# A change to a kernel

A Trainium2 kernel in raw Bass. Each change is traced through the code before it is run; then its result is given, and at the end why.

## The inputs

From the reference program:

~~~python
D_MODEL = 1024
BATCH = 1
SEQ = 256
DEPTH = 2
N_META = 16
A_HEADS = 8
A_HEAD_DIM = 64
KV_LATENT = 128
IDX_HEADS = 8
IDX_DIM = 64
TOPK_MAX = 256
Q_BLOCK = 128
R_HEADS = 4
R_QK_DIM = 64
R_V_DIM = 128
R_CHUNK = 128
ROPE_BASE = 10000.0
N_EXPERTS = 64
N_GROUPS = 8
TOP_GROUPS = 4
TOP_K = 8
D_EXPERT = 256
D_SHARED = 256
ROUTE_SCALE = 2.5
MOE_BLOCK = 128
DN_ALPHA = (2 * DEPTH) ** 0.25
DN_BETA = (8 * DEPTH) ** -0.25
EPS = 1e-6
IN_COLS = (A_HEADS * A_HEAD_DIM, KV_LATENT, IDX_HEADS * IDX_DIM, IDX_DIM, IDX_HEADS,
           R_HEADS * R_QK_DIM, R_HEADS * R_QK_DIM, R_HEADS * R_V_DIM, R_HEADS * R_V_DIM)
D_IN = sum(IN_COLS)
SPLIT_POINTS = tuple(int(v) for v in np.cumsum(IN_COLS)[:-1])
V_COL_START = SPLIT_POINTS[6]
V_COL_END = SPLIT_POINTS[7]
MIX_WIDTH = A_HEADS * A_HEAD_DIM + R_HEADS * R_V_DIM
kernel_name = "hymba_dsa_retnet_deepnorm_moe"
_drawn_inputs = setup_inputs
def setup_inputs(seed: int = 0) -> dict:
    key = jax.random.key(seed)
    ks = jax.random.split(key, 24)
    L = DEPTH
    def nrm(k, shape, scale):
        return jax.random.normal(k, shape, jnp.float32) * scale
    x = nrm(ks[0], (BATCH, SEQ, D_MODEL), 1.0)
    meta_tokens = nrm(ks[1], (N_META, D_MODEL), 1.0)
    w_in = nrm(ks[2], (L, D_MODEL, D_IN), D_MODEL ** -0.5)
    w_in = w_in.at[:, :, V_COL_START:V_COL_END].multiply(DN_BETA)
    w_uk = nrm(ks[3], (L, A_HEADS, A_HEAD_DIM, KV_LATENT), KV_LATENT ** -0.5)
    w_uv = nrm(ks[4], (L, A_HEADS, KV_LATENT, A_HEAD_DIM), KV_LATENT ** -0.5 * DN_BETA)
    kv_norm_w = 1.0 + nrm(ks[5], (L, KV_LATENT), 0.02)
    ret_norm_w = 1.0 + nrm(ks[6], (L, R_HEADS * R_V_DIM), 0.02)
    w_o = nrm(ks[7], (L, MIX_WIDTH, D_MODEL), MIX_WIDTH ** -0.5 * DN_BETA)
    ln1_g = 1.0 + nrm(ks[8], (L, D_MODEL), 0.02)
    ln1_b = nrm(ks[9], (L, D_MODEL), 0.02)
    w_router = nrm(ks[10], (L, D_MODEL, N_EXPERTS), D_MODEL ** -0.5)
    router_bias = nrm(ks[11], (L, N_EXPERTS), 0.01)
    w_gate = nrm(ks[12], (L, N_EXPERTS, D_MODEL, D_EXPERT), D_MODEL ** -0.5)
    w_up = nrm(ks[13], (L, N_EXPERTS, D_MODEL, D_EXPERT), D_MODEL ** -0.5)
    w_down = nrm(ks[14], (L, N_EXPERTS, D_EXPERT, D_MODEL), D_EXPERT ** -0.5 * DN_BETA)
    ws_gate = nrm(ks[15], (L, D_MODEL, D_SHARED), D_MODEL ** -0.5)
    ws_up = nrm(ks[16], (L, D_MODEL, D_SHARED), D_MODEL ** -0.5)
    ws_down = nrm(ks[17], (L, D_SHARED, D_MODEL), D_SHARED ** -0.5 * DN_BETA)
    ln2_g = 1.0 + nrm(ks[18], (L, D_MODEL), 0.02)
    ln2_b = nrm(ks[19], (L, D_MODEL), 0.02)
    return {"x": x, "meta_tokens": meta_tokens, "w_in": w_in, "w_uk": w_uk, "w_uv": w_uv,
            "kv_norm_w": kv_norm_w, "ret_norm_w": ret_norm_w, "w_o": w_o,
            "ln1_g": ln1_g, "ln1_b": ln1_b, "w_router": w_router, "router_bias": router_bias,
            "w_gate": w_gate, "w_up": w_up, "w_down": w_down,
            "ws_gate": ws_gate, "ws_up": ws_up, "ws_down": ws_down,
            "ln2_g": ln2_g, "ln2_b": ln2_b}
def setup_inputs(seed=0):
    import zlib
    import numpy as np
    out = dict(_drawn_inputs(seed))
    spreads = {}
    factors = {'kv_norm_w': 8.0, 'ret_norm_w': 3.068}
    for name, (base, spread) in spreads.items():
        noise = np.random.default_rng([zlib.crc32(name.encode()), seed]).standard_normal(out[name].shape)
        drawn = base * np.exp(spread * noise) if base else spread * noise
        out[name] = __import__('jax').numpy.asarray(drawn.astype(out[name].dtype))
    for name, factor in factors.items():
        out[name] = (out[name] * factor).astype(out[name].dtype)
    return out
~~~

## The kernel

This version passes the check below. Parts that the changes do not touch are left out, as marked.

~~~python
from contextlib import ExitStack
import numpy as np
import concourse.bass as bass
from concourse import mybir
F32 = mybir.dt.float32
I32 = mybir.dt.int32
ALU = mybir.AluOpType
ACT = mybir.ActivationFunctionType
AX = mybir.AxisListType.X
D = 1024
SEQ = 256
DEPTH = 2
META = 16
T = META + SEQ
A_HEADS, A_DIM, LAT = 8, 64, 128
I_HEADS = 8
N_SEL = min(256, SEQ // 4)
R_HEADS, R_QK, R_V = 4, 64, 128
# ... lines 19 to 23 left out
KC = D // 128
CHUNKS = [(0, 16), (16, 128), (144, 128)]
KEYS = [16, 144, 272]
# ... lines 27 to 29 left out
PAIRS = E // 2
# ... lines 31 to 46 left out
IN_COLS = [(1736, 2248), None, (640, 1152), (0, 512), (1224, 1736), (2248, 2760)]
# ... lines 48 to 50 left out
FIRST = [0, META]
def tally(rows):
    at, tables = 0, []
# ... lines 54 to 62 left out
PROJ_ORDER = [["v1", "v2", "v0", "ki", "ckv", "qi0", "qi1", "qi2", "qi3", "qa0", "qa1", "qa2", "qa3",
               "qk1", "qk2", "qk0"] + with_meta(l, ["g1", "g2"], "g0") for l in range(DEPTH)]
ON_DVE = ("ki", "qi1", "qi3")
PROJ = tally(PROJ_ORDER)
PROJ_ACT = tally([[n for n in row if n not in ON_DVE] for row in PROJ_ORDER])
# ... lines 68 to 76 stand in the diff
              (0, 0): {0: (6,), 1: (4, 5), 2: (2, 3)}, (1, 0): {1: (4, 5), 2: (2, 3)}}
TURNED = dict(zip(EVENTS, tally([[(n, half) for n in TURN_ORDER[e] for half in range(1 if n == 0 else 2)] for e in EVENTS])))
FEATURE_ACT = dict(zip(EVENTS, tally([[n for n in TURN_ORDER[e] if n for _ in range(1 if e == "start" else 4)]
# ... lines 80 to 91 left out
SUM_BANKS = [(4,), (0, 1), (2, 3)]
EXTRA_SUMS = [EXTRA * len(row) for row in SUM_ORDER]
SCORED = [3, 5]
SHARED = tally([[1, 2] + ([0] if l == 0 else []) for l in range(DEPTH)])
RET_ORDER = [[1, 2, 0], [1, 2]]
RET = tally(RET_ORDER)
# ... lines 98 to 104 stand in the diff
        [(2, h) for h in range(8)] + [(1, h) for h in range(8)]]
JOB_BASE = [0, 17]
# ... lines 107 to 112 stand in the diff
TENTH_AT = 384
def shape_constants():
    p = np.arange(128)
    c = {"ident": np.eye(128), "ones": np.ones((128, 128)), "alpha": ALPHA * np.eye(128)}
# ... lines 117 to 119 left out
    for n, (t0, w) in enumerate(CHUNKS):
# ... lines 121 to 136 left out
def decoder_kernel(nc, a, out):
    ctx = ExitStack()
    with ctx:
        def sb(name, shape, dt=F32):
            return ctx.enter_context(nc.sbuf_tensor(name, shape, dt))
        def sem(name):
            return ctx.enter_context(nc.semaphore(name))
        def per_layer(name):
            return [sem(f"{name}_{l}") for l in range(DEPTH)]
        bank = [ctx.enter_context(nc.psum_tensor(f"bank{i}", [128, 512], F32)) for i in range(8)]
# ... lines 147 to 153 left out
        ROWS_AT, FEATURES_AT, REGION_AT, REGION = 0, 3 * D, 3 * D + KC * T, 15232
        SMALL_AT = REGION_AT + REGION
# ... lines 156 to 158 left out
        region = arena[:, REGION_AT:SMALL_AT]
        ln_par = sb("ln_par", [128, 2, D])
        const = sb("const", [128, N_CONST])
        wuk, wuv, wr, retn_w = [arena[:, SMALL_AT + j * 512:SMALL_AT + (j + 1) * 512] for j in range(4)]
        wuk = wuk.rearrange("p (j c) -> p j c", j=4)
        wuv = wuv.rearrange("p (h d) -> p h d", h=8)
# ... lines 165 to 176 left out
        neg_max = sb("neg_max", [128, 17])
        row_sum = sb("row_sum", [128, 17])
        row_inv = sb("row_inv", [128, 17])
# ... lines 180 to 187 left out
        mx = carve([("qa", 4 * T), ("qi", 4 * T), ("kw", T), ("kd", T), ("ckvF", T), ("spare", 1360), ("ckv", 3 * 128),
                    ("ckvT", T), ("wi", 24), ("rot", 3 * 512), ("logit", 4 * T), ("v", 3 * 512), ("gate", 3 * 512),
                    ("rl", 2 * T), ("qk", 4 * T), ("lat", 8 * T), ("mask", 416), ("work", T)])
        qaT = mx["qa"].rearrange("p (b t) -> p b t", t=T)
        qiT = mx["qi"].rearrange("p (b t) -> p b t", t=T)
        kwT, kdT, ckvF = mx["kw"], mx["kd"], mx["ckvF"]
        ckv = mx["ckv"].rearrange("p (c f) -> p c f", c=3)
        ckvT = mx["ckvT"]
        wi = mx["wi"].rearrange("p (c h) -> p c h", c=3)
        rot = mx["rot"].rearrange("p (c f) -> p c f", c=3)
        rot_a, rot_b = mx["qk"][:, 0:512], mx["qk"][:, 512:1024]
        v_tok = mx["v"].rearrange("p (c f) -> p c f", c=3)
        gate = mx["gate"].rearrange("p (c f) -> p c f", c=3)
# ... lines 201 to 215 stand in the diff
                    ("gates", 192), ("logitT", T), ("score", 192),
                    ("biased", 192), ("best2", 192), ("grp", 24),
                    ("gt", 192), ("eq", 192), ("rank", 24), ("picked", 192), ("chosen", 192), ("tmp", 192),
                    ("gsum", 3), ("ginv", 3), ("cmax", 1), ("hid0", 256), ("quads", 256)])
        mo.update({name: region[:, at:at + n] for name, at, n in
# ... lines 221 to 251 left out
        k, at = {}, 0
# ... lines 253 to 269 left out
        small_mix = sem("small_mix")
# ... lines 271 to 273 left out
        ln_par_in = sem("ln_par_in")
        ln_cols_in = sem("ln_cols_in")
# ... lines 276 to 283 stand in the diff
        ckv_rstd_ready = sem("ckv_rstd_ready")
        ckv_ready = sem("ckv_ready")
# ... lines 286 to 289 left out
        q0_ready = sem("q0_ready")
        index_done = sem("index_done")
        index_relu = sem("index_relu")
# ... lines 293 to 310 left out
        logits_done = sem("logits_done")
        logits_masked = sem("logits_masked")
        max_ready = sem("max_ready")
        exp_done = sem("exp_done")
        inv_ready = sem("inv_ready")
        prob_ready = sem("prob_ready")
        prob_turned = sem("prob_turned")
# ... lines 318 to 326 stand in the diff
        ln_var_ready = sem("ln_var_ready")
# ... lines 328 to 396 left out
        def meta_quads(b, cols, rows=META):
# ... lines 398 to 400 left out
        def _(sp):
            def load_in(l, s, k0=0, k1=KC, arrived=None):
                src = w_in_v[l:l + 1, :, k0:k1, IN_COLS[s][0]:IN_COLS[s][1]].rearrange("l p k n -> (l p) k n")
                sp.dma_start(in_slot(s)[:, k0:k1, :], src).then_inc(arrived or w_in_in[s], 16)
            def load_key(l):
                for c0, c1, at in KEY_PARTS:
                    src = w_in_v[l:l + 1, :, :, c0:c1].rearrange("l p k n -> (l p) k n")
                    sp.dma_start(in_slot(KEY)[:, :, at:at + c1 - c0], src).then_inc(w_in_in[KEY], 16)
            def load_out(l, n):
                src = w_o_v[l:l + 1, :, 4 * n:4 * n + 4, :].rearrange("l p k n -> (l p) k n")
                sp.dma_start(ring[:, 1 + n, :].rearrange("p (k n) -> p k n", k=4), src).then_inc(w_in_in[1 + n], 16)
            def load_part(l, p, at, part, freed=None, user=None):
# ... lines 413 to 416 left out
                src = (gate_v, up_v, down_v)[part][bass.ds(l * PAIRS + p, 1)].rearrange("o p e n -> (o p) e n")
                if s == TENTH:
                    for e in range(2):
                        sp.dma_start(slot(s)[e], src[:, e, :]).then_inc(slot_in[s], 16)
                else:
                    sp.dma_start(slot(s), src).then_inc(slot_in[s], 16)
            def load_tenth_half(l, e):
                src = gate_v[bass.ds(l * PAIRS + 3, 1)].rearrange("o p e n -> (o p) e n")
                sp.dma_start(slot(TENTH)[e], src[:, e, :]).then_inc(slot_in[TENTH], 16)
# ... lines 426 to 449 left out
            for l in range(DEPTH):
                sp.wait_ge(proj_done, PROJ[l]["v0"])
                load_part(l, 0, 0, 0)
                sp.wait_ge(proj_done, PROJ[l]["ckv"])
# ... lines 454 to 456 left out
                sp.wait_ge(proj_done, PROJ[l]["qa3"])
                load_part(l, 1, 1, 0)
                sp.wait_ge(proj_done, PROJ[l]["qk0"])
# ... lines 460 to 466 stand in the diff
                    load_tenth_half(l, 0)
# ... lines 468 to 524 left out
            for n, half, ready, value in ((1, 0, out_ready, 1), (1, 1, out_by_pool, 1), (2, 0, out_ready, 2), (2, 1, out_ready, 3)):
                cols = slice(half * 512, (half + 1) * 512)
                sp.wait_ge(ready, value)
                sp.dma_start(out_v[:, n - 1, cols], h_tok[:, n, cols]).then_inc(out_stored, 16)
            sp.wait_ge(out_stored, 64)
        @block.tensor
        def _(pe):
            ident = k["ident"]
            mm = pe.matmul
# ... lines 534 to 650 left out
            def layer(l):
                before = "start" if l == 0 else (l - 1, 1)
                lo = FIRST[l]
                def evacuated(name):
                    if name in ON_DVE:
                        pe.wait_ge(proj_dve, PROJ_DVE[l][name])
                    else:
                        pe.wait_ge(proj_act, PROJ_ACT[l][name])
# ... lines 659 to 715 left out
                def index_scores(n, first, h0=0, h1=I_HEADS):
                    t0, w = CHUNKS[n]
                    for h in range(h0, h1):
# ... lines 719 to 726 left out
                        elif m == 4:
                            evacuated("qi2")
                        elif m == 6:
                            evacuated("qi3")
                        if m >= 4:
                            pe.wait_ge(index_relu, l * 16 + m - 3)
                        r = 64 * (h % 2)
                        keys = kdT if h % 2 else kwT
# ... lines 735 to 790 stand in the diff
                        n = (1, 2, 0)[j]
                        t0, w = CHUNKS[n]
                        if n == 0:
                            pe.wait_ge(olat_ready, LATENT_BASE[l] + len(LATENT[l]) - 1)
                        elif j == 0:
                            pe.wait_ge(logits_masked, jb + len(jobs))
                        hold_here(pe, rot_ready, l * 3 + j + 1)
                        for c in range(4):
# ... lines 799 to 818 stand in the diff
                            earlier = {"qk0": "qk1", "g1": "qk2", "g2": "qk0", "g0": "g1"}
# ... lines 820 to 825 stand in the diff
                    last = mm(bank[RET_BANK[0]][32 * h:32 * h + 32, 0:T - lo], qkT[r:r + 64, 2 + c, 0:32], qkT[r:r + 64, c, lo:T],
                              start=True, stop=True)
                last.then_inc(ret_scores, 1)
                pe.wait_ge(prob_copied, jb + len(jobs))
                for c in range(2):
                    for q0, k0, at, w in ((16, 16, 0, 256), (144, 144, 256, 128)):
                        for e in range(2):
                            r, b = 64 * e, SCORE_BANK[2 * c + e]
# ... lines 834 to 849 stand in the diff
                    if n == 0:
                        for h in range(R_HEADS):
                            rows = slice(32 * h, 32 * h + 32)
                            last = mm(b[rows, 0:128], decayed0[rows, 0:32], v_tok[rows, 0, h * 128:(h + 1) * 128], start=True, stop=True)
# ... lines 854 to 876 left out
                def project_out(n, half, kks):
                    t0, w = CHUNKS[n]
                    for kk in kks:
                        wo = ring[:, 1 + kk // 4, :].rearrange("p (k n) -> p k n", k=4)
                        if n == 0:
                            for q, o in enumerate(meta_quads(OUT_BANKS[0][0], 256)):
                                last = mm(o, mixT[kk][:, 0:w], wo[:, kk % 4, q * 256:(q + 1) * 256],
                                          start=(kk == 0), stop=(kk == KC - 1))
                        else:
# ... lines 886 to 892 stand in the diff
                project_out(1, 0, range(4))
# ... lines 894 to 1046 left out
        def _(act):
            def copy(o, i, s):
                act.activation(o, i, ACT.Copy).then_inc(s, 1)
            def rows_to_features(event, n):
# ... lines 1051 to 1057 left out
                for kk in range(4):
                    act.activation(hT[:, kk, t0:t0 + w], b[:, kk * w:(kk + 1) * w], ACT.Identity,
                                   scale=ln_gT[:, ph, l, kk:kk + 1], bias=ln_bT[:, ph, l, kk:kk + 1]).then_inc(hT_act, 1)
# ... lines 1061 to 1108 left out
            for l in range(DEPTH):
                lo = FIRST[l]
                jobs, jb = JOBS[l], JOB_BASE[l]
                def proj(name):
                    act.wait_ge(proj_done, PROJ[l][name])
                    b = bank[PROJ_BANK[name]]
                    dst = {"v": v_tok, "qk": rot, "g": gate}.get(name[:-1])
                    if dst is not None:
                        n = int(name[-1])
                        if n:
                            last = act.activation(dst[:, n, :], b[:, :], ACT.Copy)
                        elif name == "g0":
                            last = act.activation(gate[:, 0, 0:R_V], b[:, 0:R_V], ACT.Copy)
                        elif name == "v0":
                            act.wait_ge(v_zero, l + 1)
                            for q, o in enumerate(meta_quads(PROJ_BANK[name], 128, 32)):
                                last = act.activation(v_tok[32 * q:32 * q + 32, 0, q * 128:(q + 1) * 128], o, ACT.Copy)
                        else:
                            for q, o in enumerate(meta_quads(PROJ_BANK[name], 128)):
                                last = act.activation(dst[0:META, 0, q * 128:(q + 1) * 128], o, ACT.Copy)
                        last.then_inc(proj_act, 1)
                    elif name == "ckv":
                        copy(ckvF, b[:, 0:T], proj_act)
                    else:
                        copy((qiT if name[:2] == "qi" else qaT)[:, int(name[-1]), lo:T], b[:, 0:T - lo], proj_act)
# ... lines 1134 to 1138 left out
                for n, (t0, w) in enumerate(CHUNKS):
                    if n or l:
                        act.wait_ge(ckv_ssq, l * 3 + n)
                    act.activation(rl[0:w, 0, 0:128], bank[7][0:w, n * 128:(n + 1) * 128], ACT.Square,
                                   accum_out=ssq[0:w, n:n + 1]).then_inc(ckv_ssq, 1)
                proj("qi2")
                act.wait_ge(ckv_ssq, l * 3 + 3)
                def relu(n, first, h0=0, h1=I_HEADS):
                    for h in range(h0, h1):
                        m = first + h
                        act.wait_ge(index_done, l * 16 + m + 1)
                        if m >= 2:
                            act.wait_ge(index_added, l * 16 + m - 1)
# ... lines 1152 to 1198 stand in the diff
                    if j == 0:
                        act.wait_ge(rot_ready, l * 3 + 3)
                    copy(qkT[:, :, t0:t0 + w], bank[ROT_BANK[n]][:, 0:4 * w].rearrange("p (c t) -> p c t", c=4), rot_copied)
                def gate_sigmoid(n):
                    w, cols = (CHUNKS[n][1], 4 * R_V) if n else (128, R_V)
                    if RET[l][n] > 1:
                        act.wait_ge(gate_mul, RET[l][n] - 1)
                    act.wait_ge(proj_act, PROJ_ACT[l][f"g{n}"])
# ... lines 1207 to 1215 stand in the diff
                    t0, w = CHUNKS[n]
                    act.wait_ge(ret_turned, RET[l][n])
                    turned = bank[RET_BANK[n]][:, 0:512 if n else 128].rearrange("p (c t) -> p c t", c=4)
                    copy(qkT[:, :, t0:t0 + w], turned[:, :, 0:w], ret_mix)
# ... lines 1220 to 1233 left out
                act.activation(mo["xg"][:, 0:2 * XG].rearrange("p (a b) -> p a b", b=128), k["ident"].unsqueeze(1).to_broadcast([128, XG // 64, 128]),
                               ACT.Copy, scale=0.0).then_inc(rows_clear, 1)
                def shared_gate(n):
# ... lines 1237 to 1239 left out
                    if n:
# ... lines 1241 to 1243 left out
                        act.activation(gate_up[n], bank[7 - n][:, :], ACT.Copy).then_inc(shared_sig, 1)
# ... lines 1245 to 1267 left out
                else:
                    act.wait_ge(ln_shift_ready, NORM[(l, 1)][1])
                    act.activation(xhat[1][:, 1, 512:D], bank[SUM_BANKS[1][1]][:, :], ACT.Identity, scale=ln_rstd[:, 1:2],
                                   bias=ln_shift[:, 1:2]).then_inc(xhat_act, 1)
        @block.vector
        def _(dve):
            steps = [0]
            def step(ins):
                steps[0] += 1
                ins.then_inc(dve_step, 1)
            def after_steps():
                dve.wait_ge(dve_step, steps[0])
            def rows_to_features(event, n):
# ... lines 1281 to 1285 left out
                src = bank[banks[-1]][:, 0:count * w].rearrange("p (k t) -> p k t", k=count)
                dst = hT[:, ks, t0:t0 + w]
                if event == "start":
                    dve.tensor_copy(dst, src).then_inc(hT_dve, 1)
# ... lines 1290 to 1447 left out
            def round_(l, r, extra, shared_hidden=None):
                lo = FIRST[l]
# ... lines 1450 to 1482 left out
                def two_pairs(i, first=False, final=False):
                    for u in range(2):
# ... lines 1485 to 1503 left out
                        if rows_last:
                            turned(p + 1, 1 - u, i + 1, first=True)
                two_pairs(0, first=True)
                with dve.Fori(1, PAIRS // 2 - 1) as i:
                    two_pairs(i)
# ... lines 1509 to 1514 stand in the diff
            for l in range(DEPTH):
                lo = FIRST[l]
                jobs, jb = JOBS[l], JOB_BASE[l]
# ... lines 1518 to 1523 left out
                def proj(name):
                    dve.wait_ge(proj_done, PROJ[l][name])
                    dve.tensor_copy(qiT[:, int(name[-1]), lo:T], bank[PROJ_BANK[name]][:, 0:T - lo]).then_inc(proj_dve, 1)
# ... lines 1527 to 1529 left out
                dve.wait_ge(small_mix, l * 64 + 64)
# ... lines 1531 to 1535 left out
                dve.tensor_copy(ckvT, bank[5][:, 0:T]).then_inc(ckvT_ready, 1)
                proj("qi3")
                def choose(n, first):
                    K = KEYS[n]
                    wk = work[:, 0:K]
                    for h in range(I_HEADS):
                        m = first + h
                        dve.wait_ge(index_relu, l * 16 + m + 1)
# ... lines 1544 to 1546 left out
                    dve.wait_ge(index_added, l * 16 + first + 8)
                    for _ in range(N_SEL // 8):
# ... lines 1549 to 1551 left out
                        after_steps()
                    step(dve.tensor_scalar(masks[n], wk, -2e38, NEG, ALU.is_gt, ALU.mult))
                    after_steps()
                    step(dve.tensor_tensor(masks[n], masks[n], causal[n], ALU.min))
                    after_steps()
                dve.wait_ge(const_in, 16)
# ... lines 1558 to 1591 stand in the diff
                    .then_inc(ret_decayed, 1)
# ... lines 1593 to 1711 left out
        def _(pool):
            steps = [0]
            def step(ins):
                steps[0] += 1
                ins.then_inc(pool_step, 1)
            def after_steps():
                pool.wait_ge(pool_step, steps[0])
            step(pool.memset(half_pow[:, :], -0.5))
            after_steps()
            def load_mix(l):
                pool.dma_start(wuk[:, :, :], a["w_uk"][l:l + 1].rearrange("l (j e) d c -> (l e d) j c", e=2)).then_inc(small_mix, 16)
                pool.dma_start(wuv[:, :, :], a["w_uv"][l:l + 1].rearrange("l h c d -> (l c) h d")).then_inc(small_mix, 16)
                pool.dma_start(kvn_w[:, :], a["kv_norm_w"][l:l + 1, :].partition_broadcast(128)).then_inc(small_mix, 16)
# ... lines 1725 to 1884 left out
~~~

## The check

Each version is built for the chip and then run in the instruction-level simulator with its race detector on. The run must end, and the outputs must be finite and agree with the reference within bounds. A version can fail by a data race, a semaphore race, a deadlock, NaN or inf, wrong values, a read of memory that it has not written, or a refusal by the build. The simulator fills memory that was never written with NaN and refuses most reads of bytes that still belong to an earlier tile.

## Change 1, to the kernel above

~~~diff
--- before.py
+++ after.py
@@ -68,9 +68,10 @@
 PROJ_DVE = tally([[n for n in row if n in ON_DVE] for row in PROJ_ORDER])
 PROJ_BANK = {"v1": 6, "v2": 5, "v0": 2, "ki": 3, "ckv": 4, "qi0": 0, "qi1": 1, "qi2": 2, "qi3": 3, "qa0": 0, "qa1": 1,
              "qa2": 2, "qa3": 3, "qk1": 0, "qk2": 1, "qk0": 0, "g1": 1, "g2": 0, "g0": 1}
-FILL = [{2: ("qk2", 0, 4), 4: ("qk2", 4, 8), 6: ("qk0", 0, 8), 8: ("g1", 0, 4), 10: ("g1", 4, 8), 12: ("g2", 0, 4),
-         14: ("g2", 4, 8)} for l in range(DEPTH)]
-FILL[0][16] = ("g0", 0, 8)
+FILL = [[[("qk2", 0, 3)], [("qk2", 3, 6)], [("qk2", 6, 8), ("qk0", 0, 4)], [("qk0", 4, 8), ("g1", 0, 2)], [("g1", 2, 5)],
+         [("g1", 5, 8)], [("g2", 0, 3)], [("g2", 3, 6)], [("g2", 6, 8)], [("g0", 0, 8)]],
+        [[("qk2", 0, 3)], [("qk2", 3, 6)], [("qk2", 6, 8), ("qk0", 0, 4)], [("qk0", 4, 8), ("g1", 0, 2)], [("g1", 2, 5)],
+         [("g1", 5, 8)], [("g2", 0, 3)], [("g2", 3, 6)], [("g2", 6, 8)]]]
 EVENTS = ["start", (0, 0), (0, 1), (1, 0)]
 TURN_ORDER = {"start": [1, 2, 0], (0, 0): [0, 1, 2], (0, 1): [1, 2, 0], (1, 0): [1, 2]}
 TURN_BANKS = {"start": {1: (5, 7), 2: (0, 1), 0: (7,)}, (0, 1): {1: (5, 7), 2: (0, 1), 0: (7,)},
@@ -98,7 +99,6 @@
 RET_ALL = [RET[l][RET_ORDER[l][-1]] for l in range(DEPTH)]
 RET_BANK = {1: 4, 2: 5, 0: 6}
 SCORE_BANK = [4, 5, 2, 3]
-OUT_A_BANK = [0, 1, 7, 0]
 ROT_BANK = {1: 2, 2: 3, 0: 6}
 DEC = 256 + 128
 JOBS = [with_meta(0, [], (0, None)) + [(2, h) for h in range(8)] + [(1, h) for h in range(8)],
@@ -107,6 +107,13 @@
 LATENT = [[(0, [0])] + [(g + 1, list(range(1 + 4 * g, 5 + 4 * g))) for g in range(4)],
           [(g + 1, list(range(4 * g, 4 * g + 4))) for g in range(4)]]
 LATENT_BASE = [0, 5]
+STEPS = [[[0]] + [[m, m + 1] for m in range(1, 17, 2)], [[m, m + 1] for m in range(0, 16, 2)]]
+def group_of(l, m):
+    return next((at, group, members) for at, (group, members) in enumerate(LATENT[l]) if m in members)
+def slot_of(l, m):
+    return (m - 1 if l == 0 else m) % 8
+KV = ["k0", "k1", "k2", "k3", "v1", "v2", "v0"]
+KV_BANK = {"k0": 4, "k1": 5, "k2": 6, "k3": 7, "v1": 1, "v2": 2, "v0": 3}
 CONSTS = [("ident", 128), ("ones", 128), ("alpha", 128), ("cos", 96), ("sin", 96), ("decay", 4 * DEC), ("decay0", T),
           ("causal", 144 + 272), ("causal0", 16), ("iota_t", T), ("tri", 64), ("quarter", 1), ("gate_at", PAIRS)]
 N_CONST = sum(n for _, n in CONSTS)
@@ -201,15 +208,21 @@
         rl = mx["rl"].rearrange("p (b t) -> p b t", t=T)
         sg_tmp = mx["rl"][:, 0:512]
         qkT = mx["qk"].rearrange("p (b t) -> p b t", t=T)
-        latT = mx["lat"].rearrange("p (h t) -> p h t", t=T)
+        keyT = mx["lat"][:, 0:4 * T].rearrange("p (j t) -> p j t", t=T)
+        val = mx["lat"][:, 4 * T:4 * T + 1024].rearrange("p (c n) -> p c n", c=2)
+        val0 = mx["gate"][0:64, 256:512].rearrange("p (j d) -> p j d", j=4)
         masks = {1: mx["mask"][:, 0:144], 2: mx["mask"][:, 144:416]}
         work = mx["work"]
         mixT = [qaT[:, b, :] for b in range(4)] + [qkT[:, b, :] for b in range(4)]
-        pT = region[:, 1088:4160].rearrange("p (g j q) -> p g j q", g=2, j=3)
+        pT = region[:, 1088:3136].rearrange("p (g j q) -> p g j q", g=2, j=2)
+        pT0 = region[0:64, 3136:3648].rearrange("p (g q) -> p g q", g=2)
         ret_stats = region[:, 4160:4232].rearrange("p (c f) -> p c f", c=12)
         decayed = region[:, 2624:4160].rearrange("p (h n) -> p h n", h=4)
         decayed0 = region[:, 1088:1088 + T]
-        logit = mx["logit"].rearrange("p (b t) -> p b t", t=T)
+        logits_of = [mx["logit"].rearrange("p (b t) -> p b t", t=T), region[:, 3648:3648 + 4 * T].rearrange("p (b t) -> p b t", t=T)]
+        def logit(l, m):
+            s = slot_of(l, m)
+            return logits_of[s // 4][:, s % 4, :]
         o_ret = rot
         xhat = [region[:, at:at + 3072].rearrange("p (b n) -> p b n", b=3) for at in (9143, 9192)]
         mo = carve([("xg", XG_ROOM), ("xgT", 2 * 1024), ("slot7", 2048), ("selg", 2 * T), ("left", T),
@@ -276,8 +289,10 @@
         proj_done = sem("proj_done")
         proj_act = sem("proj_act")
         proj_dve = sem("proj_dve")
-        lat_done = sem("lat_done")
-        lat_ready = sem("lat_ready")
+        wuk_turned = sem("wuk_turned")
+        wuk_ready = sem("wuk_ready")
+        kv_done = sem("kv_done")
+        kv_ready = sem("kv_ready")
         ckv_turned = sem("ckv_turned")
         ckv_ssq = sem("ckv_ssq")
         ckv_var_ready = sem("ckv_var_ready")
@@ -318,9 +333,7 @@
         prob_copied = sem("prob_copied")
         olat_done = sem("olat_done")
         olat_ready = sem("olat_ready")
-        out_a_done = sem("out_a_done")
         w_o_half_used = sem("w_o_half_used")
-        out_a_ready = sem("out_a_ready")
         mix_done = sem("mix_done")
         sums_done = sem("sums_done")
         extra_done = per_layer("extra_done")
@@ -460,7 +473,7 @@
                 load_part(l, 1, 1, 1)
                 sp.wait_ge(proj_done, PROJ[l][PROJ_ORDER[l][-1]])
                 load_part(l, 1, 1, 2)
-                sp.wait_ge(out_a_done, l * 4 + 4)
+                sp.wait_ge(olat_done, LATENT_BASE[l] + len(LATENT[l]))
                 sp.dma_start(wsd, wsd_v[l:l + 1].rearrange("l p j n -> (l p) j n")).then_inc(ws_down_in, 16)
                 if l == 1:
                     sp.wait_ge(ret_decayed, l * 5 + 5)
@@ -735,56 +748,91 @@
                         mm(bank[4 + m % 4][:, 0:KEYS[n]], qiT[r:r + 64, h // 2, t0:t0 + w], keys[r:r + 64, 0:KEYS[n]],
                            start=True, stop=True).then_inc(index_done, 1)
                 index_scores(2, 0)
+                pe.wait_ge(small_mix, l * 64 + 64)
+                for j in range(4):
+                    last = pe.transpose(bank[1][:, j * 128:(j + 1) * 128], wuk[:, j, :], ident)
+                last.then_inc(wuk_turned, 1)
                 pe.wait_ge(w_in_in[QA], l * 16 + 16)
                 project_features("qa0", QA, 0, 128, lo)
+                pe.wait_ge(wuk_ready, l + 1)
                 project_features("qa1", QA, 128, 128, lo)
                 project_features("qa2", QA, 256, 128, lo)
                 index_scores(1, 8, 0, 4)
                 project_features("qa3", QA, 384, 128, lo)
                 index_scores(1, 8, 4)
-                pe.wait_ge(small_mix, l * 64 + 64)
-                for h in range(A_HEADS):
-                    if h < 4:
-                        pe.wait_ge(index_relu, l * 16 + 13 + h)
-                    else:
-                        pe.wait_ge(lat_ready, l * 8 + h - 3)
-                    if h % 2 == 0:
-                        evacuated(f"qa{h // 2}")
-                    r = 64 * (h % 2)
-                    mm(bank[4 + h % 4][:, 0:T - lo], wuk[r:r + 64, h // 2, :], qaT[r:r + 64, h // 2, lo:T],
-                       start=True, stop=True).then_inc(lat_done, 1)
+                for j in range(4):
+                    pe.wait_ge(index_relu, l * 16 + 13 + j)
+                    mm(bank[KV_BANK[f"k{j}"]][:, 0:T], wuk[:, j, :], ckvT, start=True, stop=True).then_inc(kv_done, 1)
+                evacuated("qa3")
+                for n in (1, 2):
+                    t0, w = CHUNKS[n]
+                    mm(bank[KV_BANK[f"v{n}"]][:, :], ckvT[:, t0:t0 + w], wuv.rearrange("p h d -> p (h d)"), start=True, stop=True)\
+                        .then_inc(kv_done, 1)
+                for e in range(2):
+                    last = mm(bank[KV_BANK["v0"]][32 * e:32 * e + 32, 0:256], ckvT[:, 0:32], wuv[:, e::2, :], start=True, stop=True)
+                last.then_inc(kv_done, 1)
                 pe.wait_ge(w_in_in[QK], l * 16 + 16)
                 project_tokens("qk1")
                 jobs, jb = JOBS[l], JOB_BASE[l]
-                def logits(m):
-                    n, h = jobs[m]
-                    if m >= 2:
-                        pe.wait_ge(logits_masked, jb + m - 1)
-                    elif m == 0:
-                        pe.wait_ge(lat_ready, l * 8 + 8)
-                    t0, w = CHUNKS[n]
+                def logits(ms):
+                    n = jobs[ms[0]][0]
+                    if ms[0] >= 2:
+                        pe.wait_ge(logits_masked, jb + ms[-1] - 1)
+                    elif ms[0] == 1:
+                        pe.wait_ge(logits_masked, jb + 1)
+                    else:
+                        pe.wait_ge(kv_ready, l * len(KV) + len(KV))
                     if n == 0:
                         pe.wait_ge(q0_ready, 1)
-                    q = work[:, 0:128] if n == 0 else latT[:, h, t0:t0 + w]
-                    mm(bank[2 + m % 2][:, 0:KEYS[n]], q, ckvT[:, 0:KEYS[n]], start=True, stop=True).then_inc(logits_done, 1)
+                        for j in range(4):
+                            last = mm(bank[2][32 * j:32 * j + 32, 0:16], work[:, 32 * j:32 * j + 32], keyT[:, j, 0:16], start=True, stop=True)
+                        last.then_inc(logits_done, 1)
+                        return
+                    t0, w = CHUNKS[n]
+                    for m in ms:
+                        h = jobs[m][1]
+                        r = 64 * (h % 2)
+                        mm(bank[2 + m % 2][:, 0:KEYS[n]], qaT[r:r + 64, h // 2, t0:t0 + w], keyT[r:r + 64, h // 2, 0:KEYS[n]],
+                           start=True, stop=True).then_inc(logits_done, 1)
                 def turn_probs(m):
                     n, _ = jobs[m]
+                    at, group, members = group_of(l, m)
                     pe.wait_ge(prob_ready, jb + m + 1)
                     if m >= 2:
                         pe.wait_ge(prob_copied, jb + m - 1)
-                    for j in range(n + 1):
+                    b = bank[4 + m % 2]
+                    for j in range(1, n + 1):
                         t0, w = CHUNKS[j]
-                        last = pe.transpose(bank[4 + m % 2][0:w, j * 128:(j + 1) * 128], logit[:, m % 4, t0:t0 + w], ident)
+                        last = pe.transpose(b[:, (j - 1) * 128:j * 128], logit(l, m)[:, t0:t0 + w], ident)
+                    if m == members[-1]:
+                        for i in range(4 if n else 2):
+                            src = logits_of[slot_of(l, m) // 4][:, i, :] if n else logit(l, m)
+                            r, c = 32 * (i % 2), 256 + 128 * (i // 2)
+                            last = mm(b[r:r + 32, c:c + 128], src[:, 0:32], ident, start=True, stop=True)
                     last.then_inc(prob_turned, 1)
-                def out_latent(at, group, members):
-                    n, cols = jobs[members[0]][0], 128 * len(members)
+                def out_heads(at, group, members):
+                    n, g = jobs[members[0]][0], group % 2
                     pe.wait_ge(prob_copied, jb + members[-1] + 1)
                     if at >= 2:
                         pe.wait_ge(olat_ready, LATENT_BASE[l] + at - 1)
-                    for j in range(n + 1):
-                        w = CHUNKS[j][1]
-                        last = mm(bank[7 - group % 2][:, 0:cols], ckv[0:w, j, :], pT[0:w, group % 2, j, 0:cols],
-                                  start=(j == 0), stop=(j == n))
+                    o = bank[7 - g]
+                    if n == 0:
+                        for h in range(A_HEADS):
+                            i, r, j = 32 * (h % 2), 64 * (h % 2), h // 2
+                            last = mm(o[r:r + 64, 16 * j:16 * j + 16], val0[i:i + 16, j, :], pT0[i:i + 16, g, 16 * h:16 * h + 16],
+                                      start=True, stop=True)
+                        last.then_inc(olat_done, 1)
+                        return
+                    for a in range(2):
+                        for e in range(2):
+                            i, r, h = 32 * e, 64 * e, jobs[members[2 * a + e]][1]
+                            mm(o[r:r + 64, a * 128:(a + 1) * 128], val0[i:i + 16, h // 2, :], pT0[i:i + 16, g, a * 128:(a + 1) * 128],
+                               start=True, stop=False)
+                        for j in range(n):
+                            for e in range(2):
+                                r, h, c = 64 * e, jobs[members[2 * a + e]][1], 128 * (2 * a + e)
+                                last = mm(o[r:r + 64, a * 128:(a + 1) * 128], val[:, j, 64 * h:64 * h + 64], pT[:, g, j, c:c + 128],
+                                          start=False, stop=(j == n - 1))
                     last.then_inc(olat_done, 1)
                 def turn_rotated(js):
                     for j in js:
@@ -799,20 +847,11 @@
                             last = pe.transpose(bank[ROT_BANK[n]][:, c * w:(c + 1) * w], rot[0:w, n, c * 128:(c + 1) * 128],
                                                 ident[0:w, 0:w])
                         last.then_inc(rot_turned, 1)
-                for m in range(len(jobs) + 4):
-                    if m < len(jobs):
-                        logits(m)
-                    if m == len(jobs) + 2:
-                        turn_rotated((0, 1))
-                    if 0 <= m - 3 < len(jobs):
-                        turn_probs(m - 3)
-                    if m == len(jobs) + 3:
-                        turn_rotated((2,))
-                    for at, (group, members) in enumerate(LATENT[l]):
-                        if members[-1] == m - 4:
-                            out_latent(at, group, members)
-                    if m in FILL[l]:
-                        name, k0, k1 = FILL[l][m]
+                steps = STEPS[l]
+                for s in range(len(steps) + 1):
+                    if s < len(steps):
+                        logits(steps[s])
+                    for name, k0, k1 in FILL[l][s]:
                         if k0 == 0:
                             if name == "g1":
                                 pe.wait_ge(w_in_in[G], l * 16 + 16)
@@ -820,6 +859,16 @@
                             if name in earlier:
                                 evacuated(earlier[name])
                         project_tokens(name, k0, k1)
+                    for at, (group, members) in enumerate(LATENT[l]):
+                        if s >= 2 and members[-1] == steps[s - 2][-1]:
+                            out_heads(at, group, members)
+                    if s == len(steps):
+                        turn_rotated((0, 1))
+                    if s:
+                        for m in steps[s - 1]:
+                            turn_probs(m)
+                turn_rotated((2,))
+                out_heads(len(LATENT[l]) - 1, *LATENT[l][-1])
                 pe.wait_ge(rot_copied, l * 3 + 3)
                 for h in range(R_HEADS):
                     r, c = 64 * (h % 2), h // 2
@@ -834,16 +883,6 @@
                             last = mm(bank[b][:, at:at + w], qkT[r:r + 64, 2 + c, k0:k0 + 128], qkT[r:r + 64, c, q0:T],
                                       start=True, stop=True)
                     last.then_inc(ret_scores, 1)
-                evacuated(PROJ_ORDER[l][-1])
-                evacuated("g2")
-                pe.wait_ge(olat_ready, LATENT_BASE[l] + len(LATENT[l]))
-                for h in range(A_HEADS):
-                    r = 64 * (h % 2)
-                    if h == 6:
-                        pe.wait_ge(out_a_ready, l * 4 + 1)
-                    last = mm(bank[OUT_A_BANK[h // 2]][r:r + 64, 0:T - lo], wuv[:, h, :], latT[:, h, lo:T], start=True, stop=True)
-                    if h % 2:
-                        last.then_inc(out_a_done, 1)
                 def ret_values(n):
                     t0, w = CHUNKS[n]
                     b = bank[RET_BANK[n]]
@@ -886,7 +925,9 @@
                             last = mm(bank[OUT_BANKS[n][half]][0:w, :], mixT[kk][:, t0:t0 + w],
                                       wo[:, kk % 4, half * 512:(half + 1) * 512], start=(kk == 0), stop=(kk == KC - 1))
                     return last
-                pe.wait_ge(out_a_ready, l * 4 + 4)
+                evacuated(PROJ_ORDER[l][-1])
+                evacuated("g2")
+                pe.wait_ge(olat_ready, LATENT_BASE[l] + len(LATENT[l]))
                 pe.wait_ge(w_in_in[KEY], l * 48 + 48)
                 if l == 0:
                     project_out(0, 0, range(4))
@@ -1152,47 +1193,56 @@
                         act.activation(rl[:, m % 2, 0:KEYS[n]], bank[4 + m % 4][:, 0:KEYS[n]], ACT.Relu)\
                             .then_inc(index_relu, 1)
                 relu(2, 0)
+                act.wait_ge(wuk_turned, l + 1)
+                copy(wuk.rearrange("p j c -> p (j c)"), bank[1][:, :], wuk_ready)
                 for b in range(3):
                     proj(f"qa{b}")
                 relu(1, 8, 0, 4)
                 proj("qa3")
                 relu(1, 8, 4)
-                for h in range(A_HEADS):
-                    act.wait_ge(lat_done, l * 8 + h + 1)
-                    copy(latT[:, h, lo:T], bank[4 + h % 4][:, 0:T - lo], lat_ready)
+                for at, name in enumerate(KV):
+                    act.wait_ge(kv_done, l * len(KV) + at + 1)
+                    b = bank[KV_BANK[name]]
+                    if name[0] == "k":
+                        copy(keyT[:, at, :], b[:, 0:T], kv_ready)
+                    elif name == "v0":
+                        copy(val0[:, :, :], b[0:64, 0:256].rearrange("p (j d) -> p j d", j=4), kv_ready)
+                    else:
+                        copy(val[:, int(name[1]) - 1, :], b[:, :], kv_ready)
                 proj("qk1")
                 def probs(m):
                     n, h = jobs[m]
-                    at = next(j for j, (_, members) in enumerate(LATENT[l]) if m in members)
-                    group, members = LATENT[l][at]
+                    at, group, members = group_of(l, m)
                     act.wait_ge(prob_turned, jb + m + 1)
                     if at >= 2 and m == members[0]:
                         act.wait_ge(olat_done, LATENT_BASE[l] + at - 1)
                     b, c = bank[4 + m % 2], 128 * members.index(m)
-                    first = act.activation(pT[0:16, group % 2, 0, c:c + 128], b[0:16, 0:128], ACT.Copy)
-                    if n == 0:
-                        first.then_inc(prob_copied, 1)
-                    else:
-                        act.activation(pT[:, group % 2, 1:n + 1, c:c + 128],
-                                       b[:, 128:(n + 1) * 128].rearrange("p (j q) -> p j q", j=n),
-                                       ACT.Copy).then_inc(prob_copied, 1)
+                    if n:
+                        last = act.activation(pT[:, group % 2, 0:n, c:c + 128], b[:, 0:n * 128].rearrange("p (j q) -> p j q", j=n), ACT.Copy)
+                    if m == members[-1]:
+                        cols = 256 if n else 128
+                        last = act.activation(pT0[:, group % 2, 0:cols], b[0:64, 256:256 + cols], ACT.Copy)
+                    last.then_inc(prob_copied, 1)
                 def job_probs(m):
-                    return logit[:, m % 4, 0:KEYS[jobs[m][0]]]
-                filled = {m + 1: name for m, (name, _, k1) in FILL[l].items() if k1 == KC}
-                for m in range(len(jobs) + 3):
-                    if m < len(jobs):
-                        x = job_probs(m)
-                        act.wait_ge(max_ready, jb + m + 1)
-                        act.activation(x, x, ACT.Exp, bias=neg_max[:, m:m + 1], scale=A_DIM ** -0.5,
-                                       accum_out=row_sum[:, m:m + 1]).then_inc(exp_done, 1)
-                    if 1 <= m <= len(jobs):
-                        x = job_probs(m - 1)
-                        act.wait_ge(inv_ready, jb + m)
-                        act.activation(x, x, ACT.Copy, scale=row_inv[:, m - 1:m]).then_inc(prob_ready, 1)
-                    if m in filled:
-                        proj(filled[m])
-                    if 2 <= m < len(jobs) + 2:
-                        probs(m - 2)
+                    return logit(l, m)[:, 0:KEYS[jobs[m][0]]]
+                steps = STEPS[l]
+                for s in range(len(steps) + 1):
+                    if s < len(steps):
+                        for m in steps[s]:
+                            x = job_probs(m)
+                            act.wait_ge(max_ready, jb + m + 1)
+                            act.activation(x, x, ACT.Exp, bias=neg_max[:, m:m + 1], scale=A_DIM ** -0.5,
+                                           accum_out=row_sum[:, m:m + 1]).then_inc(exp_done, 1)
+                        for m in steps[s]:
+                            x = job_probs(m)
+                            act.wait_ge(inv_ready, jb + m + 1)
+                            act.activation(x, x, ACT.Copy, scale=row_inv[:, m:m + 1]).then_inc(prob_ready, 1)
+                    for name, _, k1 in FILL[l][s]:
+                        if k1 == KC:
+                            proj(name)
+                    if s:
+                        for m in steps[s - 1]:
+                            probs(m)
                 for j, n in enumerate((1, 2, 0)):
                     t0, w = CHUNKS[n]
                     act.wait_ge(rot_turned, l * 3 + j + 1)
@@ -1207,9 +1257,6 @@
                     act.activation(sg_tmp[0:w, 0:cols], gate[0:w, n, 0:cols], ACT.Sigmoid).then_inc(gate_sig, 1)
                 act.wait_ge(index_added, l * 16 + 16)
                 gate_sigmoid(RET_ORDER[l][0])
-                for b in range(4):
-                    act.wait_ge(out_a_done, l * 4 + b + 1)
-                    copy(mixT[b][:, lo:T], bank[OUT_A_BANK[b]][:, 0:T - lo], out_a_ready)
                 for n in RET_ORDER[l][1:]:
                     gate_sigmoid(n)
                 for n in RET_ORDER[l]:
@@ -1509,6 +1556,7 @@
                 two_pairs(PAIRS // 2 - 1, final=True)
             step(dve.memset(ssq[:], 1.0))
             step(dve.memset(ret_mv[:], 1.0))
+            step(dve.memset(logit(0, 0)[:, 0:32], 0.0))
             after_steps()
             for n in (1, 2, 0):
                 rows_to_features("start", n)
@@ -1558,34 +1606,40 @@
                 choose(2, 0)
                 choose(1, 8)
                 if l == 0:
-                    dve.wait_ge(lat_ready, 8)
-                    dve.tensor_copy(work[:, 0:128].rearrange("p (h q) -> p h q", h=8), latT[:, :, 0:16]).then_inc(q0_ready, 1)
-                for m in range(len(jobs) + 4):
-                    if m < len(jobs):
+                    q0 = work[:, 0:128].rearrange("p (j q) -> p j q", j=4)
+                    dve.wait_ge(proj_act, PROJ_ACT[0]["qa3"])
+                    step(dve.memset(work[:, 0:128], 0.0))
+                    after_steps()
+                    step(dve.tensor_copy(q0[0:64, :, 0:16], qaT[0:64, :, 0:16]))
+                    after_steps()
+                    dve.tensor_copy(q0[64:128, :, 16:32], qaT[64:128, :, 0:16]).then_inc(q0_ready, 1)
+                steps_of = STEPS[l]
+                for s in range(len(steps_of) + 2):
+                    for m in steps_of[s] if s < len(steps_of) else []:
                         n = jobs[m][0]
                         dve.wait_ge(logits_done, jb + m + 1)
-                        if m >= 4:
-                            dve.wait_ge(prob_turned, jb + m - 3)
+                        if m >= 8:
+                            dve.wait_ge(prob_turned, jb + (m - 8 if l == 0 else m - 8) // 4 * 4 + 4 + (1 if l == 0 and m > 8 else 0))
                         K = KEYS[n]
-                        dve.tensor_tensor_reduce(logit[:, m % 4, 0:K], bank[2 + m % 2][:, 0:K],
+                        dve.tensor_tensor_reduce(logit(l, m)[:, 0:K], bank[2 + m % 2][:, 0:K],
                                                  k["causal0"] if n == 0 else masks[n], 1.0, -3e38, ALU.add, ALU.max,
                                                  row_max[:, m:m + 1]).then_inc(logits_masked, 1)
                         dve.wait_ge(logits_masked, jb + m + 1)
                         dve.tensor_scalar(neg_max[:, m:m + 1], row_max[:, m:m + 1], -(A_DIM ** -0.5), None, ALU.mult)\
                             .then_inc(max_ready, 1)
-                    if 1 <= m <= len(jobs):
-                        dve.wait_ge(exp_done, jb + m)
-                        dve.reciprocal(row_inv[:, m - 1:m], row_sum[:, m - 1:m]).then_inc(inv_ready, 1)
+                    for m in steps_of[s] if s < len(steps_of) else []:
+                        dve.wait_ge(exp_done, jb + m + 1)
+                        dve.reciprocal(row_inv[:, m:m + 1], row_sum[:, m:m + 1]).then_inc(inv_ready, 1)
                     for at, (group, members) in enumerate(LATENT[l]):
-                        if members[-1] == m - 4:
+                        if s >= 2 and members[-1] == steps_of[s - 2][-1]:
                             n = jobs[members[0]][0]
                             dve.wait_ge(olat_done, LATENT_BASE[l] + at + 1)
                             src = bank[7 - group % 2]
                             if n == 0:
-                                o, i_ = latT[:, :, 0:16], src[:, 0:128].rearrange("p (h q) -> p h q", h=8)
+                                o, i_ = qaT[:, :, 0:16], src[:, 0:64].rearrange("p (j q) -> p j q", j=4)
                             else:
-                                t0, h0 = CHUNKS[n][0], jobs[members[0]][1]
-                                o, i_ = latT[:, h0:h0 + 4, t0:t0 + 128], src[:, :].rearrange("p (h q) -> p h q", h=4)
+                                t0, j0 = CHUNKS[n][0], jobs[members[0]][1] // 2
+                                o, i_ = qaT[:, j0:j0 + 2, t0:t0 + 128], src[:, 0:256].rearrange("p (j q) -> p j q", j=2)
                             dve.tensor_copy(o, i_).then_inc(olat_ready, 1)
                 dve.wait_ge(ret_scores, l * 3 + 1)
                 dve.tensor_tensor(decayed0[:, 0:T - lo], bank[RET_BANK[0]][:, 0:T - lo], k["decay0"][:, lo:T], ALU.mult)\
~~~

### Trace

1. The diff, hunk by hunk.
- `FILL`: a list per step, 10 entries for layer 0 and 9 for layer 1.
- `OUT_A_BANK` removed; `STEPS`, `group_of`, `slot_of`, `KV`, `KV_BANK` added.
- SBUF: `latT` becomes `keyT` and `val`; `val0` lies in `gate[0:64, 256:512]`; `pT` is region 1088:3136, `pT0` 3136:3648; `logits_of[1]` is region 3648:4736.
- Semaphores: `lat_*` and `out_a_*` removed; `wuk_turned`, `wuk_ready`, `kv_done`, `kv_ready` added.
- SP: the `wsd` load waits on `olat_done`.
- PE: `wuk` transposed into bank 1; K/V matmuls into banks 1 to 7; paired logits in banks 2 and 3; `turn_probs` in banks 4 and 5; `out_heads` in banks 6 and 7; the `out_a` block removed.
- ACT: `wuk` copied back, K/V evacuated, new `probs`, step loop.
- DVE: memset of `logit(0, 0)[:, 0:32]`, `q0` built in `work`, new `prob_turned` wait, outputs copied into `qaT`.

2. Loop bounds. `STEPS[0]` has 9 steps, so s runs 0..9 against 10 `FILL` entries; `STEPS[1]` has 8 steps against 9 entries. Both index in range.

3. Bank 1 and `wuk`. PE now writes bank 1 right after `index_scores(2, 0)`. Its last holder is "qi1", evacuated by DVE. The printed branches show `evacuated("qi2")` and `evacuated("qi3")`; DVE's `proj("qi3")` raises `proj_dve` past "qi1". Closed by `evacuated("qi3")`. `wuk_ready` at l + 1 holds both "qa1" and the key matmuls behind ACT's copy.

4. K/V banks. Key j goes to bank 4 + j after `index_relu >= l*16 + 13 + j`, the relu of m = 12 + j in that bank. "v1", "v2", "v0" use banks 1, 2, 3 after `evacuated("qa3")`. `project_tokens("qk1")` uses bank 0. "qk2" (bank 1) at s = 0 follows `logits`, which waits `kv_ready >= 7(l+1)`. The wait for `ckvT` is in lines left out.

5. Does the `prob_turned` formula protect the logit slots? Layer 0: job m takes slot (m-1) % 8, so m = 0 takes slot 7.
- m = 8 (slot 7): 0 + 4 + 0 = 4, covering job 0's turn (count 1).
- m = 9: 0 + 4 + 1 = 5, the turn of m = 4, which also reads the meta columns of slots 0..3. Correct.
- m = 12: (4 // 4) * 4 + 4 + 1 = 9, the turn of m = 8. m = 13..15 give 9; m = 16 gives 8 + 4 + 1 = 13.
- Layer 1: m = 8..11 give jb + 4, m = 12..15 give jb + 8; both are exact.
Every value is at least the needed one, and m = 12 and m = 16 ask for one group more.

6. Do the larger values close a cycle? m = 12 is in step 6 = [11, 12]; m = 8 is in step 4 and is turned in PE iteration 5. That needs `prob_ready` of step 4 and `prob_copied` of step 3, neither of which depends on DVE's step 6. m = 16 is in step 8; m = 12 is turned in iteration 7, needing `inv_ready` of step 6. Layer 1 m = 8 is step 4; m = 3 is turned in iteration 2. No cycle. PE iteration s: `logits(s)`, fills, `out_heads` of step s-2 (ACT's `probs` ran in its iteration s-1), `turn_probs` of step s-1. `evacuated("qk2")` inside s = 2 needs ACT's iteration 2, which needs only `logits(2)`, already issued. "g1" at s = 3 waits on "qk2", "g2" on "qk0". The chain advances.

7. Banks 2 and 3. Layer 0 step [1, 2] waits `logits_masked >= 1`, freeing bank 2 from job 0; [3, 4] waits 3, covering m = 1 and 2. Layer 1 step [2, 3] waits jb + 2. Closed by those waits.

8. The meta job. `q0` puts the even head on partitions 0:64, columns 0:16 and the odd head on 64:128, columns 16:32; output row 32j + 16e + q equals 16h + q, as `causal0` had it. `turn_probs(0)` reads `logit(0, 0)[:, 0:32]`: columns 0:16 come from the reduce, 16:32 from the new memset. `logit(0, 0)` is `logits_of[1][:, 3, :]`, region 3648 + 816 = 4464..4496.

9. Does that memset survive until job 0? Carve offsets: qa 0, qi 1088, kw 2176, kd 2448, ckvF 2720, spare 2992..4352, ckv 4352..4736. `logits_of[1]` ends at 4736, so it covers `ckv`. 4464..4480 is `ckv[:, 0, 112:128]` and 4480..4496 is `ckv[:, 1, 0:16]`. The normalised `ckv` write for chunk 1 (128 rows; lines left out) comes later and replaces the zeros of columns 16:32 with finite values. They land in bank rows 16:32 and 48:64, then `pT0`; `out_heads` reads only `pT0[i:i + 16]`. No NaN, no wrong value. DVE's reduce into these bytes follows `logits_done`, which needs `keyT`, hence `ckvT`, hence the `ckv` transposes. Ordered.

10. Other aliases. `ret_stats` (4160:4232) and `decayed` lie in logit slots but are used after `ret_scores`. `pT`/`pT0` cover `qiT`, `kwT`, `kdT`, `ckvF`; ACT has seen `index_done` 16. `val0` against `gate`: `gate[:, 0, :]` is columns 0:512, and "g0" writes only 0:128. Disjoint.

11. `qaT` overwritten by DVE. Group 1 writes `qaT[:, 0:2, 144:272]` after `olat_done`, a later PE instruction than the logits of heads 0..3. The Trainium skill, PSUM page, states that matmuls start and complete in program order. Columns 0:16 are read by DVE's own `q0` copies, which PE waited on through `q0_ready`.

12. Row tiles in `out_heads`. For n = 0: `val0[i:i + 16, j, :]`, `pT0[i:i + 16, ...]` with i = 32 * (h % 2), output `o[r:r + 64]` with r = 64 * (h % 2). h = 0 is row tile 0 into partitions 0:64 of bank 7; h = 1 is row tile 32 into partitions 64:128 of the same bank; no wait lies between. The PSUM page quotes AWS that different row tiles may not access one bank at once, and that software must synchronise them; its measured error is for the same bank and quadrant. Here the alternating pair uses different quadrants. For n > 0 the case is sharper: the `start=True` matmul with K = 16 at rows 32:48 writes `o[64:128, ...]`, and two instructions later the K = 128 matmul at rows 0:128 writes the same quadrants and columns with no semaphore. The printed retention code mixes row tiles in one bank only on disjoint quadrants, so it does not cover this. The row ranges overlap, and whether that serialises the two the Trainium skill does not say. This stays open as a possible bank conflict.

13. Accumulation bits. Per a, each half opens with `start=True` on its own quadrants, then accumulates. a = 1 clears the bits after a = 0 has ended, and data stays. In `turn_probs` every write is a first write. Values: `pT0` row 32e, column 128a holds member 2a + e; `val0` row 32e holds head 2j + e from `wuv[:, e::2, :]`. Consistent.

14. Removed waits. The `out_a` block's `evacuated` and `olat_ready` waits move to before `project_out`. `ret_values` now runs without `olat_ready`, and n = 0 writes bank 6. DVE's last copy reads bank 7 - 4 % 2 = 7, and the retention products follow it in DVE's order. Bank 6 (group 3) is covered in `turn_rotated` by `olat_ready >= base + len - 1`. The position of `wsd` is left out; its new wait covers the last readers of `val` and `pT`, and ACT's and DVE's earlier reads through their chains.

15. Weighing. Counts, slots and aliases close. The riskiest new access is the mixed row-tile accumulation of step 12; a bank conflict there is possible, not certain. The forecast is a pass, with B the first alternative.

Verdict before the run: it passes the check (chance of passing: 57 in 100).

### Result

The version passed the check. It also gave the right result on a Trainium2 chip.

## Why change 1 passed

A near version failed with a data race:

~~~text
PsumBankConflict: PSUM bank conflict (core 0): PE WRITE(bank7) and the earlier PE WRITE(bank7) both use PSUM bank 7, partitions 0-31, and nothing orders them: the earlier instruction is PE instruction #240 and engine PE is only synchronized with PE instructions through #219. PSUM collision: two Tensor Engine matmuls from different row tiles (stationary operands at SBUF partitions 0 and 64, tiling mode 32x64) write the same PSUM bank quadrant (partitions 0-63 and 0-63) without ordering. The PE array runs different row tiles of one tiling mode concurrently; on trn2 this is NRT error 1004 (PSUM_COLLISION) at 4 or more fp32 columns per matmul and silently wrong sums at 1-2 columns.
[cut]
~~~

From that version to this one (the hunks that bear on the fault; 4 others are left out):

~~~diff
--- before.py
+++ after.py
@@ -211,14 +211,14 @@
         keyT = mx["lat"][:, 0:4 * T].rearrange("p (j t) -> p j t", t=T)
         val = mx["lat"][:, 4 * T:4 * T + 1024].rearrange("p (c n) -> p c n", c=2)
-        val0 = region[:, 4480:4608].rearrange("p (g d) -> p g d", g=2)
+        val0 = mx["gate"][0:64, 256:512].rearrange("p (j d) -> p j d", j=4)
         masks = {1: mx["mask"][:, 0:144], 2: mx["mask"][:, 144:416]}
         work = mx["work"]
         mixT = [qaT[:, b, :] for b in range(4)] + [qkT[:, b, :] for b in range(4)]
         pT = region[:, 1088:3136].rearrange("p (g j q) -> p g j q", g=2, j=2)
-        pT0 = region[:, 3136:3392].rearrange("p (g q) -> p g q", g=2)
+        pT0 = region[0:64, 3136:3648].rearrange("p (g q) -> p g q", g=2)
         ret_stats = region[:, 4160:4232].rearrange("p (c f) -> p c f", c=12)
         decayed = region[:, 2624:4160].rearrange("p (h n) -> p h n", h=4)
         decayed0 = region[:, 1088:1088 + T]
-        logits_of = [mx["logit"].rearrange("p (b t) -> p b t", t=T), region[:, 3392:3392 + 4 * T].rearrange("p (b t) -> p b t", t=T)]
+        logits_of = [mx["logit"].rearrange("p (b t) -> p b t", t=T), region[:, 3648:3648 + 4 * T].rearrange("p (b t) -> p b t", t=T)]
         def logit(l, m):
             s = slot_of(l, m)
@@ -818,13 +819,13 @@
                     if n == 0:
                         for h in range(A_HEADS):
-                            i, r = 32 * (h % 4), 64 * (h % 2)
-                            last = mm(o[r:r + 64, (h // 2) * 16:(h // 2 + 1) * 16], val0[i:i + 16, h // 4, :],
-                                      pT0[i:i + 16, g, 16 * h:16 * h + 16], start=True, stop=True)
+                            i, r, j = 32 * (h % 2), 64 * (h % 2), h // 2
+                            last = mm(o[r:r + 64, 16 * j:16 * j + 16], val0[i:i + 16, j, :], pT0[i:i + 16, g, 16 * h:16 * h + 16],
+                                      start=True, stop=True)
                         last.then_inc(olat_done, 1)
                         return
                     for a in range(2):
                         for e in range(2):
-                            i, r, h = 32 * (2 * a + e), 64 * e, jobs[members[2 * a + e]][1]
-                            mm(o[r:r + 64, a * 128:(a + 1) * 128], val0[i:i + 16, h // 4, :], pT0[i:i + 16, g, :],
+                            i, r, h = 32 * e, 64 * e, jobs[members[2 * a + e]][1]
+                            mm(o[r:r + 64, a * 128:(a + 1) * 128], val0[i:i + 16, h // 2, :], pT0[i:i + 16, g, a * 128:(a + 1) * 128],
                                start=True, stop=False)
                         for j in range(n):
~~~

The tightest place is `out_heads`, where 16-row matmuls from different SBUF start partitions write one bank with no semaphore between them. The rule comes from the message and agrees with the Trainium skill's PSUM page: two matmuls from different row tiles of one tiling mode must not write the same bank quadrant unordered.

The near version had `i, r = 32 * (h % 4), 64 * (h % 2)`. Head 0 reads `val0` at partition 0 and head 2 at partition 64, and both write `o[0:64]`. That fits the message: stationary operands at partitions 0 and 64, output partitions 0-63 twice, bank 7. The pair is likely h = 0 and h = 2 of group 0 (`bank[7 - g]`, g = 0), the first `out_heads` call; the message gives only instruction #240.

This version has `i, r, j = 32 * (h % 2), 64 * (h % 2), h // 2` and `i, r, h = 32 * e, 64 * e`. Row tile 0 writes only partitions 0:64 and row tile 32 only 64:128. `val0` and `pT0` shrink to `[0:64]` to match. The 128-row accumulating matmuls share those quadrants but are not 32-row tiles, so the rule as worded leaves them out; the check and the chip run both accepted them.

The trace in hindsight. Step 12 came nearest: "the alternating pair uses different quadrants" holds here, but it also held for heads 0 and 1 of the near version. What that version lacked is the stronger property that each quadrant is written from one 32-row tile only. Its open doubt, the 16-row matmul followed by the 128-row matmul on the same quadrants, is settled: no conflict was reported and the chip result was right.

Step 5 holds: in layer 0, m = 12 waits 9 against 5 and m = 16 waits 13 against 9. By the step's own figures m = 8 overshoots as well, since it waits for 4 where job 0's turn, 1, suffices.

Step 6 is false in "`evacuated("qk2")` inside s = 2": at s = 2 the product that starts is "qk0", and `earlier` maps "qk0" to "qk1", which ACT evacuates before its step loop. The first wait on "qk2" is the one for "g1" at s = 3, so the conclusion of no cycle stands.

Steps 3, 4, 9 and 14 rested in part on left-out lines: the evacuation of "qi1", the `ckvT` wait, the `ckv` write, the rest of the retention code, the place of `wsd`.

To carry over. When a change adds matmuls with 64 or fewer contraction rows that write one PSUM bank, tabulate the stationary operand's start partition against the output partitions for every loop index. Two different start partitions in one tiling mode must not map to the same quadrant without a wait or an explicit drain between them.
